# A change to a kernel

A Trainium2 kernel in raw Bass. Each change is traced through the code before it is run; then its result is given, and at the end why.

## The inputs

From the reference program:

~~~python
D_MODEL = 1024
BATCH = 1
SEQ = 1024
DEPTH = 1
MEM_LEN = 256
EPS = 1e-6
SB_HEADS = 16
SB_HEAD_DIM = 64
SB_WIDTH = SB_HEADS * SB_HEAD_DIM
SB_BLOCK = 128
SSD_EXPAND = 2
SSD_INNER = SSD_EXPAND * D_MODEL
SSD_HEAD_DIM = 64
SSD_HEADS = SSD_INNER // SSD_HEAD_DIM
SSD_GROUPS = 4
SSD_HEADS_PER_GROUP = SSD_HEADS // SSD_GROUPS
SSD_STATE = 128
SSD_CONV = 4
SSD_CHUNK = 128
SSD_CONV_DIM = SSD_INNER + 2 * SSD_GROUPS * SSD_STATE
MEM_HEADS = 4
MEM_HEAD_DIM = 256
MEM_WIDTH = MEM_HEADS * MEM_HEAD_DIM
N_BRANCHES = 3
D_FF = 4 * D_MODEL
IN_SIZES = (3 * SB_WIDTH, SSD_INNER, SSD_CONV_DIM, SSD_HEADS, MEM_WIDTH, N_BRANCHES * D_MODEL)
D_IN_PROJ = int(sum(IN_SIZES))
SPLIT_POINTS = tuple(int(v) for v in np.cumsum(IN_SIZES)[:-1])
kernel_name = "hybrid_gated_stickbreak_ssd_memxattn_block"
_drawn_inputs = setup_inputs
def setup_inputs(seed: int = 0) -> dict:
    key = jax.random.key(seed)
    ks = jax.random.split(key, 24)
    nrm = jax.random.normal
    f32 = jnp.float32
    def gain(k, n):
        return 1.0 + 0.05 * nrm(k, (DEPTH, n), f32)
    dt0 = jnp.exp(jax.random.uniform(ks[6], (DEPTH, SSD_HEADS), f32, minval=np.log(1e-3), maxval=np.log(1e-1)))
    dt_bias = dt0 + jnp.log(-jnp.expm1(-dt0))
    return {
        "x": nrm(ks[0], (BATCH, SEQ, D_MODEL), f32),
        "mem": nrm(ks[1], (BATCH, MEM_LEN, D_MODEL), f32),
        "norm_mix_pre": gain(ks[2], D_MODEL),
        "w_in": nrm(ks[3], (DEPTH, D_MODEL, D_IN_PROJ), f32) * D_MODEL ** -0.5,
        "conv_w": nrm(ks[4], (DEPTH, SSD_CONV, SSD_CONV_DIM), f32) * SSD_CONV ** -0.5,
        "conv_b": 0.02 * nrm(ks[5], (DEPTH, SSD_CONV_DIM), f32),
        "dt_bias": dt_bias,
        "a_log": jnp.log(jax.random.uniform(ks[7], (DEPTH, SSD_HEADS), f32, minval=1.0, maxval=16.0)),
        "d_skip": 1.0 + 0.1 * nrm(ks[8], (DEPTH, SSD_HEADS), f32),
        "ssd_norm": gain(ks[9], SSD_INNER),
        "norm_mem": gain(ks[10], D_MODEL),
        "w_mem_kv": nrm(ks[11], (DEPTH, D_MODEL, 2 * MEM_WIDTH), f32) * D_MODEL ** -0.5,
        "w_sb_out": nrm(ks[12], (DEPTH, SB_WIDTH, D_MODEL), f32) * SB_WIDTH ** -0.5,
        "w_ssd_out": nrm(ks[13], (DEPTH, SSD_INNER, D_MODEL), f32) * SSD_INNER ** -0.5,
        "w_mem_out": nrm(ks[14], (DEPTH, MEM_WIDTH, D_MODEL), f32) * MEM_WIDTH ** -0.5,
        "w_o": nrm(ks[15], (DEPTH, D_MODEL, D_MODEL), f32) * D_MODEL ** -0.5,
        "norm_mix_post": gain(ks[16], D_MODEL),
        "norm_mlp_pre": gain(ks[17], D_MODEL),
        "w_up": nrm(ks[18], (DEPTH, D_MODEL, D_FF), f32) * D_MODEL ** -0.5,
        "w_down": nrm(ks[19], (DEPTH, D_FF, D_MODEL), f32) * D_FF ** -0.5,
        "norm_mlp_post": gain(ks[20], D_MODEL),
    }
def setup_inputs(seed=0):
    import zlib
    import numpy as np
    out = dict(_drawn_inputs(seed))
    spreads = {}
    factors = {'conv_b': 16.615, 'norm_mem': 8.0, 'd_skip': 7.632, 'ssd_norm': 8.0}
    for name, (base, spread) in spreads.items():
        noise = np.random.default_rng([zlib.crc32(name.encode()), seed]).standard_normal(out[name].shape)
        drawn = base * np.exp(spread * noise) if base else spread * noise
        out[name] = __import__('jax').numpy.asarray(drawn.astype(out[name].dtype))
    for name, factor in factors.items():
        out[name] = (out[name] * factor).astype(out[name].dtype)
    return out
~~~

## The kernel

This version passes the check below. Parts that the changes do not touch are left out, as marked.

~~~python
from contextlib import ExitStack, contextmanager
from dataclasses import dataclass
from typing import Any
import concourse.bass as bass
from concourse import mybir
F32 = mybir.dt.float32
F32R = mybir.dt.float32r
ALU = mybir.AluOpType
ACT = mybir.ActivationFunctionType
AX_X = mybir.AxisListType.X
P = 128
D = 1024
KB = D // P
S = 1024
TB = S // P
HALF = 512
M = 256
MB = M // P
EPS = 1e-6
# ... lines 20 to 60 left out
def split3(hi, lo):
    (ah, bh), (al, bl) = hi, lo
    return ((ah, bh), (ah, bl), (al, bh))
# ... lines 64 to 66 left out
        def sb(n, shape, dt=F32):
            return ctx.enter_context(nc.sbuf_tensor(f"{name}_{n}", shape, dt))
        def sem(n):
            return nc.alloc_semaphore(f"{name}_{n}")
        x_tile, u, square = sb("x", [P, 2, D]), sb("u", [P, 2, D]), sb("sq", [P, D])
# ... lines 72 to 77 left out
        summed, rooted, inverted = sem("summed"), sem("rooted"), sem("inverted")
# ... lines 79 to 146 left out
        self.raw = ctx.enter_context(nc.sbuf_tensor(f"{name}_w", [P, 2, D], F32))
        self.hi = ctx.enter_context(nc.sbuf_tensor(f"{name}_wh", [P, 2, KB, P], F32R))
        self.lo = ctx.enter_context(nc.sbuf_tensor(f"{name}_wl", [P, 2, KB, P], F32R))
# ... lines 150 to 177 left out
    def sb(n, shape, dt=F32):
        return ctx.enter_context(nc.sbuf_tensor(f"fr_{n}", shape, dt))
    def sem(n):
        return nc.alloc_semaphore(f"fr_{n}")
# ... lines 182 to 193 left out
    x_tile, u, square = sb("x", [P, 4, D]), sb("u", [P, 2, D]), sb("sq", [P, D])
    scaled = sb("scaled", [P, 2, D])
    stats, gains, warm = sb("stats", [P, 3, TILES]), sb("gains", [P, 2, KB]), sb("warm", [P, 1])
    hi_tile, lo_tile = sb("hi", [P, 2, S], F32R), sb("lo", [P, 2, S], F32R)
    wd, wdh, wdl = sb("wd", [P, KB, 32]), sb("wdh", [P, KB, 32], F32R), sb("wdl", [P, KB, 32], F32R)
    bias_row, a_row = sb("bias", [P, 32]), sb("a", [P, 32])
    raw, capped, soft = (sb(n, [P, TB, 32]) for n in ("dtraw", "dtcap", "dtsoft"))
# ... lines 201 to 214 left out
    squared, rooted, inverted, normed = sem("squared"), sem("rooted"), sem("inverted"), sem("normed")
    turned_done, gained, u_hi, u_split = sem("turned"), sem("gained"), sem("uhi"), sem("usplit")
    gains_loaded = sem("gains")
    w_loaded, w_rounded, w_split, w_used = (
        [sem(f"{n}{s}") for s in range(SLOTS)] for n in ("wld", "whi", "wsplit", "wused"))
    kv_out, kv_stored = sem("kvout"), [sem(f"kvst{s}") for s in range(2)]
    summed, sums_out, table_dve, table_act = sem("summed"), sem("sumsout"), sem("tabledve"), sem("tableact")
# ... lines 222 to 229 left out
    def columns(t):
        return slice(t * P, (t + 1) * P)
# ... lines 232 to 247 left out
        def load_item(n):
            kind, m = ITEMS[n]
            s = n % SLOTS
            if n >= SLOTS:
                sp.wait_ge(w_split[s], n // SLOTS)
            src = a["w_in"][m] if kind == "in" else a["w_mem_kv"][m]
            sp.dma_start(w_raw[:, s], src).then_inc(w_loaded[s], 16)
# ... lines 255 to 280 left out
        for dst, src in ((gains[:, 0], a["norm_mix_pre"]), (gains[:, 1], a["norm_mem"])):
# ... lines 282 to 289 left out
        for dst, src in ((wd, a["w_dt"]), (bias_row, a["dt_bias"].broadcast_to([P, 32])),
                         (a_row, a["a_log"].broadcast_to([P, 32]))):
# ... lines 292 to 466 left out
        def invert(i):
            dve.wait_ge(rooted, i + 1)
            nc.vector.reciprocal(stats[:, 2, i:i + 1], stats[:, 1, i:i + 1]).then_inc(inverted, 1)
            dve.wait_ge(inverted, i + 1)
            if i >= 2:
                dve.wait_ge(turned_done, i - 1)
            nc.vector.tensor_scalar(u[:, i % 2], x_tile[:, i % 4], stats[:, 2, i:i + 1], None,
                                    ALU.mult).then_inc(normed, 1)
# ... lines 475 to 532 left out
    def sb(n, shape, dt=F32):
        return ctx.enter_context(nc.sbuf_tensor(f"sb_{n}", shape, dt))
    def sem(n):
        return nc.alloc_semaphore(f"sb_{n}")
# ... lines 537 to 554 left out
        sem(n) for n in ("scores", "beta", "keep", "scanned", "weighted"))
    turned, hi_done, lo_done = sem("turned"), sem("hi"), sem("lo")
    y_done, y_upper, y_out, stored = sem("ydone"), sem("yupper"), sem("yout"), sem("stored")
# ... lines 558 to 607 left out
        for half in range(2):
# ... lines 609 to 625 left out
        for dst, src in ((cw, conv_w), (cb, conv_b)):
# ... lines 627 to 825 left out
        def round_block(m):
            s = m % 2
            pool.wait_ge(ring.loaded[s], 16 * (m // 2 + 1))
            if m >= 2:
                pool.wait_ge(ring.used[s], m // 2)
            nc.gpsimd.tensor_tensor(ring.hi[:, s].rearrange("p k n -> p (k n)"), ring.raw[:, s],
                                    ring.ones[:].broadcast_to([P, D]), ALU.mult).then_inc(ring.hi_done[s], 1)
        def rest_of_block(m):
            s, flat = m % 2, "p k n -> p (k n)"
            pool.wait_ge(ring.hi_done[s], m // 2 + 1)
            nc.gpsimd.tensor_tensor(ring.lo[:, s].rearrange(flat), ring.raw[:, s],
                                    ring.hi[:, s].rearrange(flat).bitcast(F32), ALU.subtract).then_inc(ring.split[s], 1)
# ... lines 838 to 921 left out
        def sb(n, shape, dt_=F32):
            return ctx.enter_context(nc.sbuf_tensor(f"ssd_{n}", shape, dt_))
        def ps(n, shape):
            return ctx.enter_context(nc.psum_tensor(f"ssd_{n}", shape, F32))
        def sem(n):
            return nc.alloc_semaphore(f"ssd_{n}")
# ... lines 928 to 952 left out
        stored = [sem(f"stored{s}") for s in range(2)]
# ... lines 954 to 959 left out
        y_mm, off_mm, off_read, summed, y_done = (sem(n) for n in ("ymm", "offmm", "offread", "summed", "ydone"))
# ... lines 961 to 1426 left out
def merge_branches(nc, ctx, w_out, proj, kv, y, squares, ssd_gain, merged, yh, yl, plain_yl, ps, first_wh, first_wl, consts):
# ... lines 1428 to 1430 left out
    RAW, W_RAW, W_KEPT = 5, 2, 3
# ... lines 1432 to 1434 left out
    def sb(n, shape, dt=F32):
        return ctx.enter_context(nc.sbuf_tensor(f"mg_{n}", shape, dt))
    def sem(n):
        return nc.alloc_semaphore(f"mg_{n}")
    def ps_(n, shape):
        return ctx.enter_context(nc.psum_tensor(f"mg_{n}", shape, F32))
    raw = sb("raw", [P, RAW, S])
# ... lines 1442 to 1445 left out
    vh, vl = sb("vh", [P, MB, M], F32R), sb("vl", [P, MB, M], F32R)
# ... lines 1447 to 1456 left out
    w_loaded, w_hi_done, w_split, w_used = [sem(f"wld{s}") for s in range(W_RAW)], sem("whi"), sem("wsplit"), sem("wused")
    y_loaded = [sem(f"yld{s}") for s in range(RAW)]
    y_normed, y_hi, y_split, block_used = (sem(n) for n in ("ynormed", "yhi", "ysplit", "bused"))
    gate_loaded, gate_done = [sem(f"gld{s}") for s in range(2)], sem("gdone")
    multiplied, summed = sem("mult"), sem("summed")
    gain_loaded, ssq_loaded, g_summed, g_rooted, g_inverted = (
        sem(n) for n in ("gain", "ssqld", "gsum", "groot", "ginv"))
    q_loaded, q_hi, q_split, k_loaded, k_hi, k_split = (
        sem(n) for n in ("qld", "qhi", "qsplit", "kld", "khi", "ksplit"))
    v_loaded, v_turned, v_hi, v_split = (sem(n) for n in ("vld", "vturned", "vhi", "vsplit"))
    scores, topped, lessened, e_done, inverted, prob_done = (
        sem(n) for n in ("scores", "topped", "less", "e", "inverted", "prob"))
    turned, pt_hi, pt_split, y_mm, y_out = (sem(n) for n in ("turned", "pthi", "ptsplit", "ymm", "yout"))
    stored = sem("stored")
# ... lines 1471 to 1543 left out
        for slot in range(SLOTS):
# ... lines 1545 to 1587 left out
        for slot in range(SLOTS + 1):
# ... lines 1589 to 1657 left out
        def sum_squares(g, half):
            pe.wait_ge(ssq_loaded, 16 * (g + 1))
            if 2 * g + half:
                pe.wait_ge(g_rooted, 2 * g + half)
            nc.tensor.matmul(ps_n[:], consts["ones"][:], ssq[:, half * HALF:(half + 1) * HALF],
                             start=True, stop=True).then_inc(g_summed, 1)
        for slot in range(SLOTS):
# ... lines 1665 to 1748 left out
        for slot in range(SLOTS):
# ... lines 1750 to 1837 left out
        for slot in range(SLOTS + 1):
# ... lines 1839 to 1874 left out
    return Programs(sync, gpsimd, tensor, scalar, vector), MergeSignals(y_split, w_used, summed)
def mix_and_mlp(nc, ctx, merge, merged, w_o, x, mix_gain, mlp_gain, w_up, w_down, closing_gain, h, f_kept, dst, consts):
    def sem(n):
# ... lines 1878 to 1885 stand in the diff
    GROUPED = 3
    MERGED_LAST = KB
    FIRST, SECOND, THIRD = slice(0, 4), slice(4, 7), slice(7, 8)
    M_PIECES = [(t, ks) for ks in (FIRST, SECOND, THIRD) for t in range(2)] + [(t, slice(0, KB)) for t in range(2, TB)]
    M_AT = {(t, k): n for n, (t, ks) in enumerate(M_PIECES) for k in range(ks.start, ks.stop)}
    def layout(stack, view, dt):
        def sb(n, shape, dt):
            return stack.enter_context(nc.sbuf_tensor(f"ff_{view}{n}", shape, dt))
        by_name = {"far": sb("far", [P, 16, HALF], dt), "sq": sb("sq", [P, 2, S], F32), "total": sb("total", [P, 6, D], dt),
# ... lines 1895 to 1903 stand in the diff
    with ExitStack() as weights_view:
        weights = layout(weights_view, "o_", F32R)
    kept = layout(ctx, "", F32R)
    vh, vl, mh, ml, raw, square = (kept[n] for n in ("vh", "vl", "mh", "ml", "w", "sq"))
    gains, m_stats, stats = (kept[n] for n in ("gains", "mstats", "stats"))
    total, total_rest = plain["total"], plain["rest"]
    def row(region, n):
        return region[:, 2 * n:2 * n + 2].rearrange("p a n -> p (a n)")
    wh = [row(weights["near"], k) for k in range(Q)] + [row(weights["far"], k) for k in range(Q)]
    wl = [row(weights["near"], Q + k) for k in range(Q)] + [row(weights["far"], Q + k) for k in range(Q)]
    near, far = kept["near"], kept["far"]
# ... lines 1915 to 1918 left out
    p1_kept = [plain["far"][:, 8], plain["far"][:, 9]]
    u2, u3 = plain["far"][:, 10], plain["far"][:, 11]
    f_tiles = [row(plain["far"], 6), row(plain["far"], 7), square[:, 0], square[:, 1]]
# ... lines 1922 to 1929 stand in the diff
    mix, turned = [acc[:, 2], acc[:, 3], acc[:, 0]], acc[:, 1]
    PRODUCTS = (1, 5, 2, 6, 7, 4, 3)
    EARLY = [(p, c) for p in (1, 2) for c in range(2)] + [(p, c) for c in range(2) for p in (5, 6, 7, 4, 3)]
# ... lines 1933 to 1942 stand in the diff
    mixed, m_summed, m_rooted, m_inverted, m_scaled, h_added, h_stored = (
        sem(n) for n in ("mixed", "msummed", "mrooted", "minverted", "mscaled", "hadded", "hst"))
# ... lines 1945 to 1947 left out
    t1_made, t1_hi, t1_split, t2_made, t2_hi, t2_split = (
        sem(n) for n in ("t1made", "t1hi", "t1split", "t2made", "t2hi", "t2split"))
    t3_made, t3_hi, t3_split = (sem(n) for n in ("t3made", "t3hi", "t3split"))
    t4_made, t4_hi, t4_split = (sem(n) for n in ("t4made", "t4hi", "t4split"))
    front_hi, front_split, summed_up = sem("fronthi"), sem("frontsplit"), sem("sums")
    back_hi_done, back_split = [sem(f"backhi{n}") for n in range(BACK)], [sem(f"back{n}") for n in range(BACK)]
    p_done = [None] + [sem(f"p{n}") for n in range(1, 8)]
    p1_copied, u2_made, u3_made, u4_made, c22_made, c21_made, c12_made = (
        sem(n) for n in ("p1copied", "u2", "u3", "u4", "c22", "c21", "c12"))
    c11_made, c11_out, c22_out, c21_out, c12_out = (sem(n) for n in ("c11", "c11out", "c22out", "c21out", "c12out"))
    f_stored = [sem(f"fst{x}") for x in range(4)]
# ... lines 1959 to 1965 stand in the diff
        return slice(t * P, (t + 1) * P)
    def by_block(flat):
        return flat.rearrange("p (k t) -> p k t", k=KB)
    def up_slot(c):
        return (TB + c) % T_SLOTS
    def raw_slot(n):
        return (KB + n) % RAW
    def raw_loads(n):
        return (KB + n) // RAW + 1
    def quarter_of(n, k_half):
        return raw[:, raw_slot(n), k_half * HALF:(k_half + 1) * HALF]
    def by_token(flat):
# ... lines 1978 to 1983 stand in the diff
        return plain["near"][:, 4:8, columns(j)] if j else by_token(total_rest[:, 1, 0:HALF])
    def t3_raw(j):
        return plain["near"][:, 12:16, columns(j)] if j else by_token(total_rest[:, 1, HALF:D])
# ... lines 1987 to 1998 left out
    def sync(sp):
# ... lines 2000 to 2004 left out
        def raw_free(n):
# ... lines 2006 to 2009 left out
            elif (n - RAW) % 2:
                sp.wait_ge(summed_up, 4 * ((n - RAW) // 2 + 1))
                sp.wait_ge(back_split[A22], (n - RAW) // 2 + 1)
            else:
                sp.wait_ge(summed_up, 4 * ((n - RAW) // 2 + 1))
# ... lines 2015 to 2041 stand in the diff
        sp.wait_ge(merge.summed, N_Y - MERGED_LAST)
        for dst_, src in ((gain, mix_gain), (gains[:], mlp_gain)):
            sp.dma_start(dst_, src).then_inc(gains_loaded, 16)
        for t in range(T_SLOTS):
            load_tile(t)
        for t in range(TB):
            sp.wait_ge(h_added, t + 1)
            sp.dma_start(h[columns(t), :], tile[:, t % T_SLOTS]).then_inc(h_stored, 16)
            if t + T_SLOTS < TB:
                load_tile(t + T_SLOTS)
            if 1 <= t <= RAW:
                load_item(t - 1)
# ... lines 2054 to 2088 stand in the diff
        def minus(out, x, y):
            return nc.gpsimd.tensor_tensor(out, x, y, ALU.subtract)
        def first_weight_sums(c):
            upper, lower = 2 * c, 2 * c + 1
# ... lines 2093 to 2101 left out
        def last_weight_sums(c):
            upper, lower = 2 * c, 2 * c + 1
            pool.wait_ge(back_split[S3], c)
            minus(sums[2], quarter_of(upper, 0), quarter_of(lower, 0)).then_inc(summed_up, 1)
# ... lines 2106 to 2118 stand in the diff
                cols = slice(n * HALF, (n + 1) * HALF)
                for j, (l, r) in enumerate(split3((mh, wh), (ml, wl))):
                    last = nc.tensor.matmul(mix[t % T_SLOTS][:, cols], l[:, t % T_SLOTS, k], r[k][:, cols],
# ... lines 2122 to 2216 left out
        for c in range(PAIRS):
# ... lines 2218 to 2231 left out
                pe.wait_ge(t4_split, TB // 2)
            p4(c)
# ... lines 2234 to 2276 stand in the diff
        act.wait_ge(merge.summed, N_Y - 2 * KB + ks.stop)
        if t >= T_SLOTS:
            act.wait_ge(mixed, t - T_SLOTS + 1)
        nc.scalar.activation(mh[:, t % T_SLOTS, ks], merged[:, ks, columns(t)], ACT.Copy).then_inc(m_hi, 1)
# ... lines 2281 to 2297 left out
    def scalar(act):
        def root_of_mix(t):
            act.wait_ge(mixed, t + 1)
            nc.scalar.activation(m_square, mix[t % T_SLOTS], ACT.Square,
                                 accum_out=m_stats[:, 0, t:t + 1]).then_inc(m_summed, 1)
            act.wait_ge(m_summed, t + 1)
            nc.scalar.activation(m_stats[:, 1, t:t + 1], m_stats[:, 0, t:t + 1], ACT.Sqrt, scale=1.0 / D,
                                 bias=consts["eps"][:]).then_inc(m_rooted, 1)
# ... lines 2306 to 2350 left out
        def round_back(which, c):
# ... lines 2352 to 2365 left out
            nc.scalar.activation(back_hi[which], source(which, c), ACT.Copy).then_inc(back_hi_done[which], 1)
        def copy_p1(c):
            act.wait_ge(p_done[1], c + 1)
            if c >= 2:
# ... lines 2370 to 2414 stand in the diff
            round_m(act, n)
        for k in range(6, KB):
# ... lines 2417 to 2466 left out
        for c in range(PAIRS):
            more = c + 1 < PAIRS
            if c >= 2:
# ... lines 2470 to 2493 stand in the diff
        t, ks = M_PIECES[n]
        dve.wait_ge(m_hi, n + 1)
        nc.vector.tensor_tensor(ml[:, t % T_SLOTS, ks], merged[:, ks, columns(t)], mh[:, t % T_SLOTS, ks].bitcast(F32),
                                ALU.subtract).then_inc(m_split, 1)
# ... lines 2498 to 2512 left out
    def vector(dve):
# ... lines 2514 to 2612 left out
        def rest_of_front(c):
            dve.wait_ge(front_hi, c + 1)
            hi, lo = (x[:, up_slot(c)].rearrange("p k n -> p (k n)") for x in (mh, ml))
            nc.vector.tensor_tensor(lo, raw[:, raw_slot(2 * c)], hi.bitcast(F32), ALU.subtract).then_inc(front_split, 1)
        def rest_of_back(which, c):
# ... lines 2618 to 2621 left out
            nc.vector.tensor_tensor(back_lo[which], x, back_hi[which].bitcast(F32),
                                    ALU.subtract).then_inc(back_split[which], 1)
        def f_half(b, cols):
            return f_tiles[b % 4][:, cols]
        def squared_relu(b, cols, x):
            return nc.vector.scalar_tensor_tensor(f_half(b, cols), x, 0.0, x, ALU.max, ALU.mult)
        def slot_free(b):
            if b >= 4:
                dve.wait_ge(f_stored[b % 4], 16 * (b // 4))
        def c11(c):
            dve.wait_ge(p_done[2], c + 1)
            dve.wait_ge(p1_copied, c + 1)
            slot_free(2 * c)
            x = f_half(2 * c, FIRST_COLS)
            nc.vector.tensor_tensor(x, bank(2, c), p1_kept[c % 2], ALU.add).then_inc(c11_made, 1)
            dve.wait_ge(c11_made, c + 1)
# ... lines 2638 to 2665 left out
        def c12(c):
            dve.wait_ge(p_done[3], c + 1)
            dve.wait_ge(u4_made, c + 1)
            x = f_half(2 * c, LAST_COLS)
# ... lines 2670 to 2694 stand in the diff
            rest_of_m(dve, n)
        for k in range(6, KB):
# ... lines 2697 to 2759 left out
            c11(c)
        for c in range(PAIRS):
# ... lines 2762 to 2783 stand in the diff
            if more:
                rest_of_back(A22, c + 1)
# ... lines 2786 to 2808 stand in the diff
        set_, shaped = (nc.alloc_semaphore("const_set")), (nc.alloc_semaphore("const_shaped"))
        block = ctx.enter_context(nc.Block())
# ... lines 2811 to 2822 left out
def layer(nc, a, out, scratch):
    proj, qk, y, kv, h = (scratch[n] for n in ("proj", "qk", "y", "kv", "h"))
    decay, table, squares = scratch["decay"], scratch["table"], scratch["squares"]
    with ExitStack() as ctx:
        def sb(c, n, shape, dt=F32):
            return c.enter_context(nc.sbuf_tensor(n, shape, dt))
        consts = {n: sb(ctx, n, [P, P]) for n in ("ident", "tri", "hidden", "ones")}
# ... lines 2830 to 2867 left out
        with stage(nc) as rest:
            with ExitStack() as c:
# ... lines 2870 to 2872 left out
                c.enter_context(nc.psum_tensor("kept_ps", [P, 2, S], F32))
# ... lines 2874 to 2906 left out
    def columns(v):
        return np.ascontiguousarray(v.reshape(-1, P).T)
# ... lines 2909 to 2940 left out
~~~

## The check

Each version is built for the chip and then run in the instruction-level simulator with its race detector on. The run must end, and the outputs must be finite and agree with the reference within bounds. A version can fail by a data race, a semaphore race, a deadlock, NaN or inf, wrong values, a read of memory that it has not written, or a refusal by the build. The simulator fills memory that was never written with NaN and refuses most reads of bytes that still belong to an earlier tile.

## Change 1, to the kernel above

~~~diff
--- before.py
+++ after.py
@@ -1878,8 +1878,10 @@
         return nc.alloc_semaphore(f"ff_{n}")
     T_SLOTS, RAW = 3, 3
     N_UP, PAIRS, Q = FF_CHUNKS * KB, FF_CHUNKS * KB // 2, KB // 2
-    N_DOWN = 2 * N_UP
-    N_ITEMS = N_UP + N_DOWN
+    DOWN_ORDER = (1, 5, 6, 3, 7, 2, 4)
+    N_DOWN = len(DOWN_ORDER) * PAIRS
+    CHAINED, PLAIN_SUM = (5, 6, 4), 7
+    D_SLOTS = 6
     BACK, SUMS = 5, 4
     S1, S2, S3, A22, S4 = range(BACK)
     FIRST_COLS, LAST_COLS = slice(0, HALF), slice(HALF, S)
@@ -1895,9 +1897,9 @@
                    "vh": sb("vh", [P, KB, S], dt), "w": sb("w", [P, RAW, D], F32),
                    "mh": sb("mh", [P, T_SLOTS, KB, P], F32R), "ml": sb("ml", [P, T_SLOTS, KB, P], F32R),
                    "near": sb("near", [P, 16, HALF], dt), "vl": sb("vl", [P, KB, S], dt), "rest": sb("rest", [P, 2, D], dt)}
-        sb("end", [P, 48], F32)
+        sb("end", [P, 32], F32)
         by_name |= {"gains": sb("gains", [P, KB], F32), "mstats": sb("mstats", [P, 6, TB], F32),
-                    "stats": sb("stats", [P, 3, TB], F32)}
+                    "stats": sb("stats", [P, 5, TB], F32)}
         return by_name
     with ExitStack() as plain_view:
         plain = layout(plain_view, "f_", F32)
@@ -1922,8 +1924,9 @@
     back = [kept["total"][:, n] for n in (2, 0, 1, 4, 5)]
     back_hi, back_lo = [x[:, 0:HALF] for x in back], [x[:, HALF:D] for x in back]
     sums = [x[:, half * HALF:(half + 1) * HALF] for x in (total[:, 3], total_rest[:, 0]) for half in range(2)]
-    out_tiles, h_tiles = plain["vh"], plain["vl"]
-    closing, closing_square = row(plain["near"], 0), square[:, 0]
+    s_tiles = [total_rest[:, 1, x * HALF:(x + 1) * HALF] for x in range(2)]
+    out_tiles, h_tiles = plain["vh"], [row(plain["near"], t) for t in range(TB)]
+    closing, closing_square = row(plain["far"], 0), square[:, 0]
     tile, gain, u = total[:, 0:3], total[:, 3], total[:, 4:6]
     scaled, m_square = square[:, 0], square[:, 1]
     acc = ctx.enter_context(nc.psum_tensor("ff_ps", [P, 4, D], F32))
@@ -1933,10 +1936,22 @@
     SEQUENCE = EARLY + [(p, c) for c in range(2, PAIRS) for p in PRODUCTS]
     BANKS = (0, 1, 4, 5, 6, 7, 2, 3)
     BANK_OF = {at: BANKS[n % len(BANKS)] for n, at in enumerate(SEQUENCE)}
-    DOWN_PS = (0, 2, 3, 1)
+    DOWN_PS = ((0, 1, 5, 6), (4, 7, 2, 3))
+    GROUP_OF = {1: 0, 6: 0, 7: 0, 4: 0, 5: 1, 3: 1, 2: 1}
+    def one_bank(b):
+        return acc[:, b // 2, (b % 2) * HALF:(b % 2 + 1) * HALF]
     def bank(p, c):
-        b = BANK_OF[p, c]
-        return acc[:, b // 2, (b % 2) * HALF:(b % 2 + 1) * HALF]
+        return one_bank(BANK_OF[p, c])
+    def down_bank(p, local):
+        return one_bank(DOWN_PS[GROUP_OF[p]][local])
+    def down_item(n):
+        return DOWN_ORDER[n // PAIRS], n % PAIRS
+    def copies_before(p):
+        return 4 * (1, 5, 6).index(p)
+    def sums_before(p):
+        return 4 * (3, 7, 2).index(p)
+    def down_end(p):
+        return 4 * (DOWN_ORDER.index(p) + 1)
     gains_loaded = sem("gains")
     w_loaded, tile_loaded = [sem(f"wld{s}") for s in range(RAW)], [sem(f"tld{s}") for s in range(T_SLOTS)]
     o_hi, o_split, m_hi, m_split = (sem(n) for n in ("ohi", "osplit", "mhi", "msplit"))
@@ -1959,7 +1974,9 @@
     f_loaded = [sem(f"fld{x}") for x in range(SUMS)]
     dn_hi, dn_split, f_hi, f_split, block_used, part_done = (
         sem(n) for n in ("dnhi", "dnsplit", "fhi", "fsplit", "blockused", "partdone"))
-    emptied, h_back = [sem(f"emptied{x}") for x in range(2)], sem("hback")
+    d_loaded, dn_summed = [sem(f"dld{x}") for x in range(D_SLOTS)], sem("dnsummed")
+    f_summed, s_stored, h_back = sem("fsummed"), sem("sst"), sem("hback")
+    copied_out, added_out, partial_set, half_weighed = (sem(n) for n in ("copiedout", "addedout", "partial", "halfweighed"))
     summed, rooted, inverted, scaled_done, finished, last_added, stored = (
         sem(n) for n in ("summed", "rooted", "inverted", "scaled", "finished", "lastadded", "stored"))
     def columns(t):
@@ -1978,6 +1995,23 @@
         return flat.rearrange("p (k t) -> p k t", k=Q)
     def f_raw(n):
         return sums[n % SUMS]
+    def chain(c):
+        half = c // KB
+        return plain["vl"][:, c % KB, half * HALF:(half + 1) * HALF]
+    def d_raw(n):
+        r = n % D_SLOTS
+        return raw[:, r // 2, (r % 2) * HALF:(r % 2 + 1) * HALF]
+    def d_source(n):
+        p, c = down_item(n)
+        return chain(c) if p == 1 or p in CHAINED else d_raw(n)
+    def d_half(x, n):
+        r = n % D_SLOTS
+        return x[:, r // 2].rearrange("p k n -> p (k n)")[:, (r % 2) * HALF:(r % 2 + 1) * HALF]
+    def item_done(engine, n):
+        if n % PAIRS == PAIRS - 1:
+            engine.wait_ge(part_done, 4 * (n // PAIRS + 1))
+        else:
+            engine.wait_ge(block_used, n - n // PAIRS + 1)
     def v_of(t):
         return by_block(total[:, 4] if t == TB - 1 else total_rest[:, 0])
     def t2_raw(j):
@@ -2015,27 +2049,54 @@
                 sp.wait_ge(front_split, (n - RAW) // 2 + 1)
         def load_item(n):
             raw_free(n)
-            src = w_up[n] if n < N_UP else w_down[(n - N_UP) % N_UP]
-            sp.dma_start(raw[:, raw_slot(n)], src).then_inc(w_loaded[raw_slot(n)], 16)
+            sp.dma_start(raw[:, raw_slot(n)], w_up[n]).then_inc(w_loaded[raw_slot(n)], 16)
         def store_lower(c):
             sp.wait_ge(c21_out, c + 1)
             sp.wait_ge(c22_out, c + 1)
             x = (2 * c + 1) % 4
             sp.dma_start(f_kept[2 * c + 1], f_tiles[x]).then_inc(f_stored[x], 16)
-        def store_upper(c):
-            sp.wait_ge(c11_out, c + 1)
-            sp.wait_ge(c12_out, c + 1)
+        def store_sums(c):
             x = (2 * c) % 4
+            sp.wait_ge(f_summed, 4 * c + 3)
             sp.dma_start(f_kept[2 * c], f_tiles[x]).then_inc(f_stored[x], 16)
+            sp.dma_start(f_kept[N_UP + 2 * c], total_rest[:, 1]).then_inc(s_stored, 16)
+            sp.wait_ge(f_summed, 4 * c + 4)
+            sp.dma_start(f_kept[N_UP + 2 * c + 1][:, FIRST_COLS],
+                         f_tiles[x + 1][:, FIRST_COLS]).then_inc(f_stored[x + 1], 16)
         def load_f(n):
-            b, cols = n % N_UP, (FIRST_COLS, LAST_COLS)[n // N_UP]
+            p, c = down_item(n)
             if n < SUMS:
                 for which in (S1, S2, S3, S4):
                     sp.wait_ge(back_split[which], PAIRS)
             else:
                 sp.wait_ge(f_split, n - SUMS + 1)
-            sp.wait_ge(f_stored[b % 4], 16 * (b // 4 + 1))
-            sp.dma_start(f_raw(n), f_kept[b, :, cols]).then_inc(f_loaded[n % SUMS], 16)
+            if n < PAIRS:
+                sp.wait_ge(f_stored[2 * c % 4], 16 * (2 * c // 4 + 1))
+            if n == PAIRS:
+                for x in range(4):
+                    sp.wait_ge(f_stored[x], 16 * (1 + x % 2) * N_UP // 4)
+                sp.wait_ge(s_stored, 16 * PAIRS)
+            at, cols = {1: (2 * c, FIRST_COLS), 5: (N_UP + 2 * c, FIRST_COLS), 6: (N_UP + 2 * c, LAST_COLS),
+                        3: (N_UP + 2 * c + 1, FIRST_COLS), 7: (2 * c, LAST_COLS), 2: (2 * c + 1, FIRST_COLS),
+                        4: (2 * c + 1, LAST_COLS)}[p]
+            sp.dma_start(f_raw(n), f_kept[at][:, cols]).then_inc(f_loaded[n % SUMS], 16)
+        def load_down(n):
+            p, c = down_item(n)
+            if n < KB:
+                sp.wait_ge(p_done[1 if n < Q else 2], PAIRS)
+            if n == KB:
+                sp.wait_ge(p_done[3], PAIRS)
+            if n >= D_SLOTS:
+                sp.wait_ge(dn_split, n - D_SLOTS + 1)
+            if n == PAIRS:
+                sp.wait_ge(summed_up, 4 * PAIRS)
+                sp.wait_ge(front_split, PAIRS)
+                sp.wait_ge(back_split[A22], PAIRS)
+            at, cols = {1: (2 * c, FIRST_COLS), 5: (2 * c, LAST_COLS), 6: (2 * c + 1, LAST_COLS),
+                        3: (2 * c + 1, LAST_COLS), 7: (2 * c, FIRST_COLS), 2: (2 * c + 1, FIRST_COLS),
+                        4: (2 * c + 1, FIRST_COLS)}[p]
+            dst_ = chain(c) if p == 1 else d_raw(n)
+            sp.dma_start(dst_, w_down[at][:, cols]).then_inc(d_loaded[n % D_SLOTS], 16)
         for k in range(6, KB):
             load_w(sp, k)
         sp.wait_ge(merge.w_used, N_Y)
@@ -2054,35 +2115,37 @@
         load_item(3)
         for c in range(PAIRS):
             for n in (2 * c + 4, 2 * c + 5):
-                load_item(n)
+                if n < N_UP:
+                    load_item(n)
             if c == PAIRS - 1:
-                for n in range(2):
+                for n in range(Q):
+                    load_down(n)
+                for n in range(SUMS):
                     load_f(n)
+            if c:
+                store_sums(c - 1)
+            if c == PAIRS - 1:
+                for n in range(Q, D_SLOTS):
+                    load_down(n)
             store_lower(c)
-            store_upper(c)
-        for n in range(2, SUMS):
-            load_f(n)
-        sp.wait_ge(p_done[3], PAIRS)
-        sp.wait_ge(h_stored, 16 * TB)
         for n in range(N_DOWN):
-            if n + RAW < N_DOWN:
-                if N_UP + n + RAW >= N_UP + 4:
-                    load_item(N_UP + n + RAW)
+            if n + D_SLOTS < N_DOWN:
+                load_down(n + D_SLOTS)
             if n + SUMS < N_DOWN:
                 load_f(n + SUMS)
-            if n == 8:
+            if n == Q:
+                store_sums(PAIRS - 1)
+            if n == 4 * PAIRS:
+                sp.wait_ge(h_stored, 16 * TB)
                 sp.dma_start(closing, closing_gain).then_inc(gains_loaded, 16)
-            if 8 <= n < 8 + TB:
-                sp.dma_start(h_tiles[:, n - 8], h[columns(n - 8), :]).then_inc(h_back, 16)
-            for t in range(TB // 2):
-                if n == N_UP + 12 + 5 * t:
-                    sp.wait_ge(finished, t + 1)
-                    sp.dma_start(dst[columns(t), :], out_tiles[:, t]).then_inc(stored, 16)
+            if 4 * PAIRS < n <= 4 * PAIRS + TB:
+                t = n - 4 * PAIRS - 1
+                sp.dma_start(h_tiles[t], h[columns(t), :]).then_inc(h_back, 16)
+        for t in range(TB // 2):
+            sp.wait_ge(finished, t + 1)
+            sp.dma_start(dst[columns(t), :], out_tiles[:, t]).then_inc(stored, 16)
         for t in range(TB // 2, TB):
-            if t == TB - 1:
-                sp.wait_ge(last_added, 1)
-            else:
-                sp.wait_ge(finished, t + 1)
+            sp.wait_ge(last_added, t - TB // 2 + 1)
             sp.dma_start(dst[columns(t), :], out_tiles[:, t]).then_inc(stored, 16)
         sp.wait_ge(stored, 16 * TB)
     def gpsimd(pool):
@@ -2106,13 +2169,48 @@
             pool.wait_ge(summed_up, 4 * c + 3)
             pool.wait_ge(back_split[S4], c)
             minus(sums[3], quarter_of(upper, 1), sums[1]).then_inc(summed_up, 1)
+        def f_sums(c):
+            upper, lower = f_tiles[2 * c % 4], f_tiles[(2 * c + 1) % 4]
+            if c == 0:
+                pool.wait_ge(t2_split, 1)
+                pool.wait_ge(t3_split, 1)
+                pool.wait_ge(t4_made, 1)
+            else:
+                pool.wait_ge(s_stored, 16 * c)
+            pool.wait_ge(c12_out, c + 1)
+            pool.wait_ge(c22_out, c + 1)
+            nc.gpsimd.tensor_tensor(s_tiles[0], upper[:, LAST_COLS], lower[:, LAST_COLS], ALU.add).then_inc(f_summed, 1)
+            pool.wait_ge(f_summed, 4 * c + 1)
+            pool.wait_ge(c11_out, c + 1)
+            minus(s_tiles[1], s_tiles[0], upper[:, FIRST_COLS]).then_inc(f_summed, 1)
+            minus(upper[:, LAST_COLS], upper[:, FIRST_COLS], upper[:, LAST_COLS]).then_inc(f_summed, 1)
+            pool.wait_ge(f_summed, 4 * c + 2)
+            x = (2 * c + 1) % 4
+            pool.wait_ge(f_stored[x], 32 * ((2 * c + 1) // 4) + 16)
+            minus(lower[:, FIRST_COLS], lower[:, FIRST_COLS], s_tiles[1]).then_inc(f_summed, 1)
+        def down_sum(n):
+            p, c = down_item(n)
+            pool.wait_ge(d_loaded[n % D_SLOTS], 16 * (n // D_SLOTS + 1))
+            pool.wait_ge(dn_split, n - PAIRS + 1)
+            if p == PLAIN_SUM:
+                minus(d_raw(n), chain(c), d_raw(n)).then_inc(dn_summed, 1)
+            else:
+                minus(chain(c), d_raw(n), chain(c)).then_inc(dn_summed, 1)
         for c in range(1, PAIRS):
             first_weight_sums(c)
             last_weight_sums(c)
-        for t in range(TB - 1):
-            pool.wait_ge(scaled_done, t + 1)
-            pool.wait_ge(h_back, 16 * TB)
-            nc.gpsimd.tensor_tensor(out_tiles[:, t], out_tiles[:, t], h_tiles[:, t], ALU.add).then_inc(finished, 1)
+            if c >= 2:
+                f_sums(c - 2)
+        for c in range(PAIRS - 2, PAIRS):
+            f_sums(c)
+        for n in range(N_DOWN):
+            if down_item(n)[0] in (*CHAINED, PLAIN_SUM):
+                down_sum(n)
+            for t in range(TB // 2):
+                if n == 6 * PAIRS + 5 + 3 * t:
+                    pool.wait_ge(scaled_done, t + 1)
+                    pool.wait_ge(h_back, 16 * TB)
+                    nc.gpsimd.tensor_tensor(out_tiles[:, t], out_tiles[:, t], h_tiles[t], ALU.add).then_inc(finished, 1)
     def tensor(pe):
         def products(t, k):
             for n in range(2):
@@ -2234,43 +2332,48 @@
             if c == 0:
                 pe.wait_ge(v_split, TB)
             p3(c)
-        def down(n, t, first, last):
-            local = t % (TB // 2)
+        def down(n, local):
+            p, c = down_item(n)
             pe.wait_ge(dn_split, n + 1)
             pe.wait_ge(f_split, n + 1)
-            slot = up_slot(PAIRS + n)
-            dn = tuple(x[:, slot].rearrange("p k n -> p (k n)") for x in (mh, ml))
-            for hf in range(2):
-                cols = slice(hf * HALF, (hf + 1) * HALF)
-                for j, (l, r) in enumerate(split3((back_hi[n % BACK], dn[0]), (back_lo[n % BACK], dn[1]))):
-                    done = nc.tensor.matmul(acc[:, DOWN_PS[local], cols], l[:, columns(local)], r[:, cols],
-                                            start=(first and j == 0), stop=(last and j == 2))
+            dn = d_half(mh, n), d_half(ml, n)
+            begins = p in (1, 5, 2)
+            for j, (l, r) in enumerate(split3((back_hi[n % BACK], dn[0]), (back_lo[n % BACK], dn[1]))):
+                done = nc.tensor.matmul(down_bank(p, local), l[:, columns(local)], r,
+                                        start=(begins and c == 0 and j == 0), stop=(c == PAIRS - 1 and j == 2),
+                                        skip_group_check=True)
             return done
-        pe.wait_ge(c12_made, PAIRS - 1)
-        pe.wait_ge(p1_copied, PAIRS)
+        def group_free(p, local):
+            if p == 1:
+                for signal, count in (((c12_made, PAIRS - 1),), ((p1_copied, PAIRS),), ((c11_made, PAIRS),),
+                                      ((u2_made, PAIRS),))[local]:
+                    pe.wait_ge(signal, count)
+            if p == 5 and local == 0:
+                for signal in (u3_made, c22_made, u4_made, c21_made, c12_made):
+                    pe.wait_ge(signal, PAIRS)
+            if p == 6:
+                pe.wait_ge(copied_out, copies_before(1) + local + 1)
+            if p == 3:
+                pe.wait_ge(copied_out, copies_before(5) + local + 1)
+            if p == 7:
+                pe.wait_ge(copied_out, copies_before(6) + local + 1)
+            if p == 2:
+                pe.wait_ge(added_out, sums_before(3) + local + 1)
+            if p == 4:
+                pe.wait_ge(added_out, sums_before(7) + local + 1)
         for n in range(N_DOWN - GROUPED):
+            p, c = down_item(n)
             for local in range(TB // 2):
-                t = (n // N_UP) * TB // 2 + local
-                if n == 0 and local == 1:
-                    pe.wait_ge(c11_made, PAIRS)
-                    pe.wait_ge(c22_made, PAIRS)
-                    pe.wait_ge(u4_made, PAIRS)
-                if n == 0 and local == 2:
-                    pe.wait_ge(u2_made, PAIRS)
-                    pe.wait_ge(u3_made, PAIRS)
-                if n == 0 and local == 3:
-                    pe.wait_ge(c21_made, PAIRS)
-                    pe.wait_ge(c12_made, PAIRS)
-                if n == N_UP:
-                    pe.wait_ge(emptied[local % 2], local // 2 + 1)
-                done = down(n, t, n % N_UP == 0, n % N_UP == N_UP - 1)
-                if n == N_UP - 1:
+                if c == 0:
+                    group_free(p, local)
+                done = down(n, local)
+                if c == PAIRS - 1:
                     done.then_inc(part_done, 1)
-            if n != N_UP - 1:
+            if c < PAIRS - 1:
                 done.then_inc(block_used, 1)
-        for t in range(TB // 2, TB):
+        for local in range(TB // 2):
             for n in range(N_DOWN - GROUPED, N_DOWN):
-                done = down(n, t, False, n == N_DOWN - 1)
+                done = down(n, local)
             done.then_inc(part_done, 1)
     def round_m(act, n):
         t, ks = M_PIECES[n]
@@ -2370,45 +2473,51 @@
                 act.wait_ge(u2_made, c - 1)
                 act.wait_ge(c11_made, c - 1)
             nc.scalar.activation(p1_kept[c % 2], bank(1, c), ACT.Copy).then_inc(p1_copied, 1)
-        def round_block(n):
-            item = N_UP + n
-            act.wait_ge(w_loaded[raw_slot(item)], 16 * raw_loads(item))
-            if n < T_SLOTS:
-                act.wait_ge(p_done[2], PAIRS - T_SLOTS + n + 1)
+        def round_down(n):
+            p, c = down_item(n)
+            if p in (*CHAINED, PLAIN_SUM):
+                q = DOWN_ORDER.index(p) * PAIRS + c
+                act.wait_ge(dn_summed, sum(down_item(x)[0] in (*CHAINED, PLAIN_SUM) for x in range(q + 1)))
             else:
-                act.wait_ge(block_used, n - T_SLOTS + 1 - (n - T_SLOTS >= N_UP - 1))
-                if n - T_SLOTS == N_UP - 1:
-                    act.wait_ge(part_done, TB // 2)
-            nc.scalar.activation(mh[:, up_slot(PAIRS + n)].rearrange("p k n -> p (k n)"), raw[:, raw_slot(item)],
-                                 ACT.Copy).then_inc(dn_hi, 1)
+                act.wait_ge(d_loaded[n % D_SLOTS], 16 * (n // D_SLOTS + 1))
+            if n < D_SLOTS:
+                act.wait_ge(p_done[2], PAIRS - T_SLOTS + n // 2 + 1)
+            else:
+                item_done(act, n - D_SLOTS)
+            nc.scalar.activation(d_half(mh, n), d_source(n), ACT.Copy).then_inc(dn_hi, 1)
         def round_f(n):
             act.wait_ge(f_loaded[n % SUMS], 16 * (n // SUMS + 1))
             if n < BACK:
                 act.wait_ge(p_done[(5, 6, 7, 4, 3)[n]], PAIRS)
             else:
-                act.wait_ge(block_used, n - BACK + 1 - (n - BACK >= N_UP - 1))
-                if n - BACK == N_UP - 1:
-                    act.wait_ge(part_done, TB // 2)
+                item_done(act, n - BACK)
             nc.scalar.activation(back_hi[n % BACK], f_raw(n), ACT.Copy).then_inc(f_hi, 1)
-        def empty(local):
-            act.wait_ge(part_done, local + 1)
-            nc.scalar.activation(out_tiles[:, local], acc[:, DOWN_PS[local]], ACT.Copy).then_inc(emptied[0], 1)
+        def copy_out(p, local):
+            act.wait_ge(part_done, down_end(p) - 3 + local)
+            t, cols = {1: (local, FIRST_COLS), 5: (4 + local, LAST_COLS), 6: (local, LAST_COLS)}[p]
+            nc.scalar.activation(out_tiles[:, t, cols], down_bank(p, local), ACT.Copy).then_inc(copied_out, 1)
+        def sum_squares(t, column, x):
+            nc.scalar.activation(closing_square[:, 0:x.shape[-1]], x, ACT.Square,
+                                 accum_out=stats[:, column, t:t + 1]).then_inc(summed, 1)
+        def square_of_half(local):
+            act.wait_ge(added_out, sums_before(7) + local + 1)
+            if local:
+                act.wait_ge(summed, local)
+            sum_squares(4 + local, 3, out_tiles[:, 4 + local, LAST_COLS])
         def root_of_out(t):
             if t < TB // 2:
-                act.wait_ge(emptied[t % 2], t // 2 + 1)
-                result = out_tiles[:, t]
+                act.wait_ge(added_out, sums_before(2) + t + 1)
+                act.wait_ge(summed, 4 + t)
+                sum_squares(t, 0, out_tiles[:, t])
             else:
-                act.wait_ge(part_done, t + 1)
-                result = acc[:, DOWN_PS[t - TB // 2]]
-            if t:
-                act.wait_ge(summed, t)
-            else:
-                for x in range(4):
-                    act.wait_ge(f_stored[x], 16 * N_UP // 4)
-            nc.scalar.activation(closing_square, result, ACT.Square, accum_out=stats[:, 0, t:t + 1]).then_inc(summed, 1)
-            act.wait_ge(summed, t + 1)
+                act.wait_ge(part_done, down_end(4) - 7 + t)
+                act.wait_ge(summed, 4 + t)
+                sum_squares(t, 0, down_bank(4, t - 4))
+            act.wait_ge(summed, 5 + t)
+            if t == TB // 2:
+                act.wait_ge(partial_set, 4)
             nc.scalar.activation(stats[:, 1, t:t + 1], stats[:, 0, t:t + 1], ACT.Sqrt, scale=1.0 / D,
-                                 bias=consts["eps"][:]).then_inc(rooted, 1)
+                                 bias=consts["eps"][:] if t < TB // 2 else stats[:, 4, t:t + 1]).then_inc(rooted, 1)
         for k in range(4, 6):
             round_w(act, k)
         for n in range(4, 6):
@@ -2470,24 +2579,23 @@
                 copy_p1(c)
             if c + 2 < PAIRS:
                 round_front(c + 2)
-            if c + 2 >= PAIRS:
-                round_block(c + 2 - PAIRS)
             for which in (S1, S2, S3, A22, S4):
                 if more:
                     round_back(which, c + 1)
                 elif which in (S1, S2):
+                    round_down(which)
                     round_f(which)
-        round_block(2)
         for n in range(2, N_DOWN):
+            round_down(n)
             round_f(n)
-            if n + 1 < N_DOWN and n >= 2:
-                round_block(n + 1)
-            if n == N_UP:
-                empty(0)
-                empty(2)
-            for t in range(TB // 2):
-                if n == N_UP + 6 + 5 * t:
-                    root_of_out(t)
+            for local in range(TB // 2):
+                for p in (1, 5, 6):
+                    if n == (DOWN_ORDER.index(p) + 1) * PAIRS + local:
+                        copy_out(p, local)
+                if n == 5 * PAIRS + 2 + local:
+                    square_of_half(local)
+                if n == 6 * PAIRS + 2 + 2 * local:
+                    root_of_out(local)
         for t in range(TB // 2, TB):
             root_of_out(t)
     def rest_of_m(dve, n):
@@ -2670,25 +2778,46 @@
             nc.vector.tensor_tensor(x, bank(3, c), u2, ALU.add).then_inc(c12_made, 1)
             dve.wait_ge(c12_made, c + 1)
             squared_relu(2 * c, LAST_COLS, x).then_inc(c12_out, 1)
-        def rest_of_block(n):
+        def rest_of_down(n):
             dve.wait_ge(dn_hi, n + 1)
-            hi, lo = (x[:, up_slot(PAIRS + n)].rearrange("p k n -> p (k n)") for x in (mh, ml))
-            nc.vector.tensor_tensor(lo, raw[:, raw_slot(N_UP + n)], hi.bitcast(F32), ALU.subtract).then_inc(dn_split, 1)
+            nc.vector.tensor_tensor(d_half(ml, n), d_source(n), d_half(mh, n).bitcast(F32),
+                                    ALU.subtract).then_inc(dn_split, 1)
         def rest_of_f(n):
             dve.wait_ge(f_hi, n + 1)
             nc.vector.tensor_tensor(back_lo[n % BACK], f_raw(n), back_hi[n % BACK].bitcast(F32),
                                     ALU.subtract).then_inc(f_split, 1)
-        def empty(local):
-            dve.wait_ge(part_done, local + 1)
-            nc.vector.tensor_copy(out_tiles[:, local], acc[:, DOWN_PS[local]]).then_inc(emptied[1], 1)
-        def scale(t):
+        def add_out(p, local):
+            t, cols, kept = {3: (local, LAST_COLS, 6), 7: (4 + local, LAST_COLS, 5), 2: (local, FIRST_COLS, 1)}[p]
+            dve.wait_ge(part_done, down_end(p) - 3 + local)
+            dve.wait_ge(copied_out, copies_before(kept) + local + 1)
+            nc.vector.tensor_tensor(out_tiles[:, t, cols], down_bank(p, local), out_tiles[:, t, cols],
+                                    ALU.add).then_inc(added_out, 1)
+        def weigh_half(local):
+            t = 4 + local
+            dve.wait_ge(summed, local + 1)
+            dve.wait_ge(gains_loaded, 48)
+            nc.vector.tensor_scalar(stats[:, 4, t:t + 1], stats[:, 3, t:t + 1], 1.0 / D, EPS,
+                                    ALU.mult, ALU.add).then_inc(partial_set, 1)
+            nc.vector.tensor_tensor(out_tiles[:, t, LAST_COLS], out_tiles[:, t, LAST_COLS], closing[:, LAST_COLS],
+                                    ALU.mult).then_inc(half_weighed, 1)
+        def invert(t):
             dve.wait_ge(rooted, t + 1)
             nc.vector.reciprocal(stats[:, 2, t:t + 1], stats[:, 1, t:t + 1]).then_inc(inverted, 1)
             dve.wait_ge(inverted, t + 1)
-            dve.wait_ge(gains_loaded, 48)
-            result = out_tiles[:, t] if t < TB // 2 else acc[:, DOWN_PS[t - TB // 2]]
-            nc.vector.scalar_tensor_tensor(out_tiles[:, t], result, stats[:, 2, t:t + 1], closing,
+        def scale(t):
+            invert(t)
+            nc.vector.scalar_tensor_tensor(out_tiles[:, t], out_tiles[:, t], stats[:, 2, t:t + 1], closing,
                                            ALU.mult, ALU.mult).then_inc(scaled_done, 1)
+        def finish(t):
+            local = t - TB // 2
+            dve.wait_ge(summed, 5 + t)
+            nc.vector.tensor_tensor(out_tiles[:, t, FIRST_COLS], down_bank(4, local), closing[:, FIRST_COLS],
+                                    ALU.mult).then_inc(half_weighed, 1)
+            invert(t)
+            dve.wait_ge(h_back, 16 * TB)
+            dve.wait_ge(half_weighed, 5 + local)
+            nc.vector.scalar_tensor_tensor(out_tiles[:, t], out_tiles[:, t], stats[:, 2, t:t + 1], h_tiles[t],
+                                           ALU.mult, ALU.add).then_inc(last_added, 1)
         for k in range(4, 6):
             rest_of_w(dve, k)
         for n in range(4, 6):
@@ -2762,22 +2891,22 @@
             more = c + 1 < PAIRS
             if c + 2 < PAIRS:
                 rest_of_front(c + 2)
-            if c + 2 >= PAIRS:
-                rest_of_block(c + 2 - PAIRS)
             if more:
                 rest_of_back(S1, c + 1)
-            else:
-                rest_of_f(0)
             if c >= 2:
                 c11(c)
             make_u2(c)
             if more:
                 rest_of_back(S2, c + 1)
             else:
-                rest_of_f(1)
+                rest_of_down(0)
+                rest_of_f(0)
             make_u3(c)
             make_u4(c)
             c22(c)
+            if not more:
+                rest_of_down(1)
+                rest_of_f(1)
             if more:
                 rest_of_back(S3, c + 1)
             c21(c)
@@ -2786,23 +2915,19 @@
             c12(c)
             if more:
                 rest_of_back(S4, c + 1)
-        rest_of_block(2)
         for n in range(2, N_DOWN):
+            rest_of_down(n)
             rest_of_f(n)
-            if n + 1 < N_DOWN and n >= 2:
-                rest_of_block(n + 1)
-            if n == N_UP:
-                empty(1)
-                empty(3)
-            for t in range(TB // 2):
-                if n == N_UP + 6 + 5 * t:
-                    scale(t)
+            for local in range(TB // 2):
+                for p in (3, 7, 2):
+                    if n == (DOWN_ORDER.index(p) + 1) * PAIRS + local:
+                        add_out(p, local)
+                if n == 5 * PAIRS + 4 + local:
+                    weigh_half(local)
+                if n == 6 * PAIRS + 4 + 2 * local:
+                    scale(local)
         for t in range(TB // 2, TB):
-            scale(t)
-        dve.wait_ge(scaled_done, TB)
-        dve.wait_ge(h_back, 16 * TB)
-        nc.vector.tensor_tensor(out_tiles[:, TB - 1], out_tiles[:, TB - 1], h_tiles[:, TB - 1],
-                                ALU.add).then_inc(last_added, 1)
+            finish(t)
     return Programs(sync, gpsimd, tensor, scalar, vector), EarlyMix(early_loads, early_rounds, early_rests)
 def set_constants(nc, consts):
     with stage(nc) as ctx:
~~~

### Trace

**Step 1, the hunks in order.**
- Constants: `DOWN_ORDER`, `CHAINED`, `PLAIN_SUM`, `D_SLOTS = 6`; `N_DOWN` = 7·16 = 112. The down projection becomes a seven-product scheme.
- Layout: `end` 48→32, `stats` 3→5 rows of TB.
- Aliases: `s_tiles` in `total_rest[:, 1]`, `h_tiles` in `near`, `closing` in `far`.
- Banks: `DOWN_PS` holds two groups of four single PSUM banks.
- Semaphores: `d_loaded`, `dn_summed`, `f_summed`, `s_stored`, `copied_out`, `added_out`, `partial_set`, `half_weighed`; `emptied` goes.
- Helpers: `chain` in `vl`, `d_raw` in `raw`, `d_half` in `mh`/`ml`, `item_done`.
- SP: `store_upper` becomes `store_sums`, with three stores; `load_f` is rewritten and `load_down` is new.
- Pool: adds `f_sums`, `down_sum`, and final adds for four tiles.
- PE: new `down` and `group_free`.
- ACT and DVE: `round_down`, `copy_out`, `square_of_half`, `root_of_out`; `rest_of_down`, `add_out`, `weigh_half`, `scale`, `finish`.

**Step 2, space.** `end` loses 16 floats and `stats` gains 2·8 = 16, so the total is unchanged. `h_tiles[7]` is `near[:, 14:16]`, which is inside 16 entries. The first dimension of `f_kept` is not printed, while the new code indexes it to 63; that line cannot be judged here.

**Step 3, PSUM groups.** Does p6 lose p1's sum? `begins = p in (1, 5, 2)` means p6, p7 and p4 accumulate in group 0's banks 0, 1, 5, 6, and p3 accumulates on p5 in banks 4, 7, 2, 3. Each product's first item runs `group_free`. For p6, local 0, it waits `copied_out` ≥ 0+0+1; p3 local 0 waits for 5; p7 waits for 9; p2 waits `added_out` ≥ 1 and p4 waits for 5. ACT issues the copies at n = 16–19, 32–35 and 48–51, one product before they are needed. Every local has its own bank, so one start flag does not clear another group.

**Step 4, item counts.** `item_done` at n = 14 wants `block_used` ≥ 15; at n = 15 it wants `part_done` ≥ 4; at n = 16 it wants 16−1+1 = 16. PE increments `block_used` 15 times in the first product, then once at n = 16, so the counts agree. ACT's last call asks about 111−5 = 106, before the grouped items 109–111. The counts hold.

**Step 5, chain and raw buffers.** `down_sum` at n = 16 waits `dn_split` ≥ 1, when `chain(0)` has been rounded and subtracted. p7 at n = 64 reads `chain(0)`, last written at n = 32; p4 at n = 96 writes it later, behind its own wait for `dn_split` ≥ 81. `d_raw` is reloaded after `dn_split` ≥ n−5, and at n = 16 SP also waits for `summed_up`, `front_split` and `back_split[A22]`. These waits cover the slots.

**Step 6, the last up round: deadlock?** SP at c = 15 waits `p_done[1]` ≥ 16 before `store_sums(14)`. Does p1(15) need that store? DVE's `c11(15)` needs `f_stored[2]` ≥ 112, from `store_sums(13)`, issued at SP's c = 14. `rest_of_f(1)` needs `p_done[6]` ≥ 16. The eight-bank ring puts (6,15) on the bank of (2,14), (7,15) on (6,14), (4,15) on (7,14) and (3,15) on (4,14); DVE consumes those in round 14. Pool's `f_sums(14)` needs stores issued at SP's c = 14. No cycle appears in the printed lines.

**Step 7, counts on `f_stored`, even slots.** An even slot gets one store per use, issued after `f_summed` ≥ 4c+3. `slot_free(4)` wants `f_stored[0]` ≥ 16, which is `store_sums(0)`'s first DMA. Pool's three operations touching that tile precede it. This slot is safe.

**Step 8, odd slots.** Now each use has two stores. `store_lower(c)` gives the first 16. Then Pool waits `f_stored[x], 32 * ((2 * c + 1) // 4) + 16`, rewrites `lower[:, FIRST_COLS]`, and `store_sums` sends `f_tiles[x + 1][:, FIRST_COLS]` for the second 16. Does the reuse guard follow? The printed guard is unchanged: `dve.wait_ge(f_stored[b % 4], 16 * (b // 4))`. For b = 5 it asks for 16, which `store_lower(0)` alone meets; the tile is finished at 32. For b = 29 it asks for 112, while slot 1 reaches 224 after seven full uses. `load_f` itself counts double, with `16 * (1 + x % 2) * N_UP // 4`.

The bodies of `c22` and `c21` are left out, but `store_lower` shows that their outputs form `f_tiles[(2c+1)%4]`. They are unchanged, and in the old version slot 1 held only 16 at b = 5 before reuse; an unseen wait for 32 there would have hung it.

**Step 9, is the reuse ordered some other way?** Pool's part is: DVE's `rest_of_back(S1, 3)` depends on Pool's sums for c = 3, queued after `f_sums(0)`; the cores are FIFO and complete an instruction together. So Pool's rewrite precedes round 3's sums, and `store_lower(0)` too is complete.

The second store is what remains. Its only increment takes `f_stored[1]` to 32. Before c21(2), the printed waits are `f_stored[0]` ≥ 16 for an earlier DMA, and `s_stored`, also for an earlier DMA. `rest_of_front(4)` waits on load 8, issued by SP after that store. The Trainium skill's DMA page says that within one queue of one SDMA engine a later descriptor's completion implies that an earlier one has finished reading, so round 2 might be argued safe on those grounds.

**Step 10, the round without a later load.** Take c = 14. The second store of `store_sums(12)` is issued at SP's c = 13, after loads 30 and 31. At c = 14 `if n < N_UP` excludes loads 32 and 33, and DVE's `if c + 2 < PAIRS` skips `rest_of_front(16)`. DVE's `c11(14)` waits `f_stored[0]` ≥ 112, the first store of `store_sums(12)`, which precedes the one in question. The S sums for c = 15 follow `f_sums(12)` on Pool, whose waits concern `s_stored` ≥ 192 and `store_lower(12)`. None observes the last half-store. So c21(14) writes `f_tiles[1][:, FIRST_COLS]` while nothing orders the DMA that reads it. The same holds for slot 3 under a plain semaphore reading. Corrupting the stored A-side sum is possible in principle; in time the DMA likely finishes first.

**Step 11, the tail.** `closing_square` is `square[:, 0]`, also `f_tiles[2]`, and the old explicit wait on `f_stored` left `root_of_out`. `load_f(16)` now waits for every `f_stored`, and later products depend on it through `f_loaded`, so that closes. `finish` waits `half_weighed` ≥ 5+local, after four `weigh_half` and its own increment. One PSUM input per DVE instruction holds throughout.

**Step 12, weighing.** Arithmetic, banks and liveness hold on the printed lines. The fault met first is the odd-slot reuse guard, stale at 16 per use while the slot now has two stores. The race detector should report a DVE write against the half-tile store's read. The expectation is a data race in the up rounds, before any wrong output.

Verdict before the run: it fails with a data race (chance of passing: 19 in 100).

### Result

The version failed with a data race.

~~~text
RaceCondition: Single-core race (core 0)
WRITE(ff_f_far) without proper synchronization with prior op READ(ff_f_far) that updates ff_fst1 to 224, but this WRITE only waited on ff_fst1 >= 208. The prior op is SDMA packets on HWDGE queue of SP (qSPDynamicHW) engines 0,1,2,3,4,5,6,7,8,9,10,11,12,13,14,15 (#902 on engine 0).
Prior Instruction I-17888 :  SP DMACopy wait:S[ff_fsummed]>=52 out=[dt.float32@scratch_proj_set+7471104:[[1024, 128], [1, 512]]] in=[dt.float32@ff_f_far_set+7168:[[8192, 128], [1, 512]]] queue=qSPDynamicHW mode=Copy oob_is_err=True cce_op=AluOpType.bypass single_packet=False ant_dge_precooked=True  update:S[ff_fst1]+=16
Current Instruction I-29162 : DVE TensorTensor wait:S[ff_p4]>=15 out=[dt.float32@ff_f_far_set+7168:[[8192, 128], [1, 512]]] in=[dt.float32@ff_f_far_set+5632:[[8192, 128], [1, 512]], dt.float32@ff_ps_set+1536:[[4096, 128], [1, 512]]] op=AluOpType.subtract  update:S[ff_c21]++1
~~~

## Trying a fix

Steps 8 and 10 found this fault: the DVE subtract is `c21(14)`, the SP read is `store_sums(12)`'s half-store, taking `ff_fst1` to 224. The observed 208 is Pool's count. A repair must make `slot_free` count two stores per odd slot, likely called before `c22` writes.

~~~diff
--- before.py
+++ after.py
@@ -2736,5 +2736,5 @@
         def slot_free(b):
             if b >= 4:
-                dve.wait_ge(f_stored[b % 4], 16 * (b // 4))
+                dve.wait_ge(f_stored[b % 4], 16 * (1 + b % 2) * (b // 4))
         def c11(c):
             dve.wait_ge(p_done[2], c + 1)
~~~

For b = 29 the guard now asks 224, exactly the half-store's count; for b = 5 it asks 32. Even slots keep their counts. The half-store of c−2 is issued in SP's round c−1 and needs only DVE work before round c, so no cycle appears. The main risks are that the left-out `c22` does not call `slot_free(2 * c + 1)`, and a second fault in the down projection that the race hid. Chance of passing: 77 in 100.

The patched version passed the check.

The pass bears out the doubled odd-slot guard, and the patch cures the fault; the patched version was not run on a chip. That `c22` calls `slot_free` for odd tiles was a guess at left-out lines. "A repair must make `slot_free` count" is too strong: a separate DVE wait for the same count before `c22(c)` would serve. "needs only DVE work" is false: `store_sums` also waits for Pool's `f_summed`. A reused odd tile now waits for its half-store; nothing else is given up.

## Why change 1 failed

The rule is on the Trainium skill's DMA page: the ordering available to a kernel author is the completion semaphore, at its full count. Before the change `store_upper` and `store_lower` stored each tile once, so 16 per use was exact. On a chip DVE could overwrite the half-tile while it is read, corrupting product 3's operand (not run).

The trace in hindsight. Steps 8 and 10 decided it: the stale guard, and the exact pair of half-store and write. One false detail in step 9: before c21(2) it lists "`s_stored`, also for an earlier DMA", but `f_sums(0)` takes the `c == 0` branch and waits on no `s_stored`; the first such wait is in `f_sums(1)`, queued after the c = 3 sums. The report at 224 rather than earlier fits step 9's argument about round 2, without proving it. Step 8 rested on left-out `c22` and `c21` bodies; the message confirms the writer. Slot 3, named in step 10, is not in the message; the patched version's factor covers it too. Step 2's doubt about `f_kept` is eased by the pass.

To carry over. When a change adds a second DMA that increments a slot's semaphore on each use, recount every wait that frees the slot, unchanged guards included, and check the last rounds, where later loads no longer give an incidental order.
